# A change to a kernel

A Trainium2 kernel in raw Bass. Each change is traced through the code before it is run; then its result is given, and at the end why.

## The inputs

From the reference program:

~~~python
D_MODEL = 1024
BATCH = 1
SEQ = 1024
DEPTH = 1
HEAD_DIM = 64
N_Q_HEADS = 8
N_KV_HEADS = 2
Q_PER_KV = N_Q_HEADS // N_KV_HEADS
ATTN_WIDTH = N_Q_HEADS * HEAD_DIM
KV_WIDTH = N_KV_HEADS * HEAD_DIM
WINDOW = 128
ATTN_BLOCK = WINDOW
CONV_WIDTH = D_MODEL // 2
CONV_KERNEL = 31
MIX_WIDTH = ATTN_WIDTH + CONV_WIDTH
IN_WIDTH = ATTN_WIDTH + 2 * KV_WIDTH + 2 * CONV_WIDTH
N_EXPERTS = 32
TOP_K = 4
D_EXPERT = D_MODEL
SWIGLU_LIMIT = 7.0
SWIGLU_ALPHA = 1.702
EXPERT_BLOCK = 128
RMS_EPS = 1e-5
LN_EPS = 1e-5
kernel_name = "hymba_conformer_swa_sink_moe"
_drawn_inputs = setup_inputs
def setup_inputs(seed: int = 0) -> dict:
    key = jax.random.key(seed)
    ks = jax.random.split(key, 24)
    f32 = jnp.float32
    def nrm(k, shape, scale):
        return jax.random.normal(k, shape, f32) * scale
    L = DEPTH
    return {
        "x": nrm(ks[0], (BATCH, SEQ, D_MODEL), 1.0),
        "g_mix": 1.0 + nrm(ks[1], (L, D_MODEL), 0.02),
        "w_in": nrm(ks[2], (L, D_MODEL, IN_WIDTH), D_MODEL ** -0.5),
        "b_in": nrm(ks[3], (L, IN_WIDTH), 0.02),
        "sinks": nrm(ks[4], (L, N_Q_HEADS), 0.5),
        "w_dw": nrm(ks[5], (L, CONV_KERNEL, CONV_WIDTH), CONV_KERNEL ** -0.5),
        "b_dw": nrm(ks[6], (L, CONV_WIDTH), 0.02),
        "ln_g": 1.0 + nrm(ks[7], (L, CONV_WIDTH), 0.02),
        "ln_b": nrm(ks[8], (L, CONV_WIDTH), 0.02),
        "g_attn_out": 1.0 + nrm(ks[9], (L, ATTN_WIDTH), 0.02),
        "g_conv_out": 1.0 + nrm(ks[10], (L, CONV_WIDTH), 0.02),
        "w_out": nrm(ks[11], (L, MIX_WIDTH, D_MODEL), MIX_WIDTH ** -0.5),
        "b_out": nrm(ks[12], (L, D_MODEL), 0.02),
        "g_ffn": 1.0 + nrm(ks[13], (L, D_MODEL), 0.02),
        "w_router": nrm(ks[14], (L, D_MODEL, N_EXPERTS), D_MODEL ** -0.5),
        "b_router": nrm(ks[15], (L, N_EXPERTS), 0.01),
        "w1": nrm(ks[16], (L, N_EXPERTS, D_MODEL, 2 * D_EXPERT), D_MODEL ** -0.5),
        "b1": nrm(ks[17], (L, N_EXPERTS, 2 * D_EXPERT), 0.02),
        "w2": nrm(ks[18], (L, N_EXPERTS, D_EXPERT, D_MODEL), D_EXPERT ** -0.5),
        "b2": nrm(ks[19], (L, N_EXPERTS, D_MODEL), 0.02),
        "g_final": 1.0 + nrm(ks[20], (D_MODEL,), 0.02),
    }
def setup_inputs(seed=0):
    import zlib
    import numpy as np
    out = dict(_drawn_inputs(seed))
    spreads = {}
    factors = {'sinks': 4.76, 'b_router': 2.713, 'b1': 6.849, 'b2': 7.955, 'g_final': 2.95}
    for name, (base, spread) in spreads.items():
        noise = np.random.default_rng([zlib.crc32(name.encode()), seed]).standard_normal(out[name].shape)
        drawn = base * np.exp(spread * noise) if base else spread * noise
        out[name] = __import__('jax').numpy.asarray(drawn.astype(out[name].dtype))
    for name, factor in factors.items():
        out[name] = (out[name] * factor).astype(out[name].dtype)
    return out
~~~

## The kernel

This version passes the check below. Parts that the changes do not touch are left out, as marked.

~~~python
import concourse.bass as bass
from concourse import mybir
from contextlib import ExitStack
F32 = mybir.dt.float32
F16 = mybir.dt.float16
BF16 = mybir.dt.bfloat16
U32 = mybir.dt.uint32
I32 = mybir.dt.int32
ALU = mybir.AluOpType
ACT = mybir.ActivationFunctionType
AXX = mybir.AxisListType.X
P = 128
SEQ = 1024
D = 1024
T = SEQ // P
KC = D // P
# ... lines 17 to 19 left out
CT = CW // P
TAPS = 31
NE, TOPK = 32, 4
HALF = 512
UNIT = KC * HALF
KV_UNIT = KC * 256
RING = 3
MIX_UNITS = 6
W1_UNITS, W2_UNITS = 4, 2
ITEM_UNITS = W1_UNITS + W2_UNITS
ITEM_ROWS = 256
WIDTHS = (64, 96, 128, 160, 192, 224, 256)
ITEMS = NE + SEQ * TOPK // ITEM_ROWS
# ... lines 33 to 38 stand in the diff
W_SCALE, X_SCALE = 64.0, 16.0
Z_SCALE = W_SCALE * X_SCALE
LIMIT, ALPHA = 7.0, 1.702
EPS = 1e-5
SCORE_SCALE = HD ** -0.5
OUT_SCALE = X_SCALE * D ** 0.5
PARAMS = {}
_at = 0
for _name, _n in (("b_gate", CT), ("b_a", CT), ("b_q", GROUP), ("b_k", 1), ("w_dw", CT * TAPS), ("b_dw", CT),
                  ("ln_g", CT), ("ln_b", CT), ("g_attn", CT), ("g_conv", CT), ("sinks", HEADS)):
    PARAMS[_name] = (_at, _at + _n)
    _at += _n
N_PARAMS = _at
# ... lines 52 to 59 left out
def hymba_layer_kernel(nc, x, w_units, w_kv, params, rows, b_v, b_router, w_router, b1, b2, consts, table0, zeros, out):
    h_rows = nc.dram_tensor("h_rows", (SEQ + SPARE, D), F32, kind="Internal").ap()
    y_rows = nc.dram_tensor("y_rows", (SEQ + SPARE, D), F32, kind="Internal").ap()
    table = nc.dram_tensor("slot_table", (NE * SEQ, 2), U32, kind="Internal").ap()
    ctx = ExitStack()
    with ctx:
        def sem(name):
            return ctx.enter_context(nc.semaphore(name))
# ... lines 68 to 70 left out
        KB = 256
        arena = ctx.enter_context(nc.sbuf_tensor("arena", [P, 111 * KB + 192], F32))
        ps = ctx.enter_context(nc.psum_tensor("ps", [P, 8, HALF], F32))
        def view(word, shape, dt=F32):
            n = 1
            for s in shape:
                n *= s
            words = n * (4 if dt in (F32, U32, I32) else 2) // 4
            v = arena[:, int(word):int(word) + words]
            if dt != F32:
                v = v.bitcast(dt)
            if len(shape) == 2:
                v = v.rearrange("p (a b) -> p a b", a=shape[0])
            if len(shape) == 3:
                v = v.rearrange("p (a b c) -> p a b c", a=shape[0], b=shape[1])
            return v
        A, B, C, DD, G, E, K = 0, 32 * KB, 56 * KB, 65 * KB, 81 * KB, 93 * KB, 101 * KB
        u_hi = view(A, (KC, SEQ), F16)
        u_lo = view(A + 16 * KB, (KC, SEQ), F16)
        q_t = view(B, (GROUP, SEQ))
        k_t = view(B + 16 * KB, (SEQ,))
        v_sb = view(B + 20 * KB, (T, P))
        cu = [view(C, (TAPS - 1 + SEQ,)), view(C + TAPS - 1 + SEQ, (TAPS - 1 + SEQ,)),
              view(G, (TAPS - 1 + SEQ,)), view(G + TAPS - 1 + SEQ, (TAPS - 1 + SEQ,))]
        conv = view(DD, (CT, SEQ))
        tap_part = view(G + 2 * (TAPS - 1 + SEQ), (2, SEQ - DVE_TOKENS))
        x_in = view(G, (2, D))
        xn = view(G + 8 * KB, (D,))
        g_mix = view(E, (D,))
        band_f = view(E + 4 * KB, (2 * P,))
        sg = view(E, (2, HALF))
        mix_hi = view(A, (2 * CT, SEQ), F16)
        mix_lo = view(A + 16 * KB, (2 * CT, SEQ), F16)
        prob = view(G, (2, GROUP, 2 * P))
# ... lines 105 to 112 stand in the diff
        ht_lo = view(G + 10 * KB, (KC, P), F16)
        b2_sb = view(E, (D,))
        wr = view(E + 4 * KB, (KC * NE,))
        wr_hi = view(E + 5 * KB, (KC, NE), F16)
        wr_lo = view(E + 5.5 * KB, (KC, NE), F16)
        xg = view(A, (2, D))
        xt_hi = view(A + 8 * KB, (KC, ITEM_ROWS), F16)
        xt_lo = view(A + 12 * KB, (KC, ITEM_ROWS), F16)
        act_hi = view(A + 16 * KB, (KC, ITEM_ROWS), F16)
        act_lo = view(A + 20 * KB, (KC, ITEM_ROWS), F16)
        y_sb = view(A + 24 * KB, (2, D))
        b1_sb = view(C, (2 * KC, NE))
        g_top = view(C + 2 * KB, (KC, NE))
# ... lines 126 to 129 left out
        glu = view(DD, (2, ITEM_ROWS))
        lin = view(DD + 2 * KB, (2, ITEM_ROWS))
        sig = view(DD + 4 * KB, (2, ITEM_ROWS))
        gs = view(DD + 6 * KB, (2, ITEM_ROWS))
        act = view(DD + 8 * KB, (2, ITEM_ROWS))
        idx_all = view(DD + 10 * KB, (ITEMS, 2, 2), U32)
        idx_g = view(DD + 11 * KB, (2, 2), U32)
        idx_s = view(DD + 11 * KB + 4, (2, 2), U32)
        fin = view(B, (6, D))
        g_final = view(G, (D,))
# ... lines 140 to 160 left out
        rs = small((2, HALF))
        neg_sinks = small((HEADS,))
        ss1, rs1, ss2, rs2, ss3, rs3 = (small((T,)) for _ in range(6))
# ... lines 164 to 179 left out
        slots = view(DD + 13 * KB, (T, TOPK), U32)
        pay = view(DD + 13 * KB + 32, (T, TOPK * 2), U32)
        mb = view(DD + 13 * KB + 96, (T, NE), BF16)
        gt_sb = view(E + 7.5 * KB, (P,))
        cnt, xe, st, en = (small((1,)) for _ in range(4))
        itm = view(DD + 14 * KB, (4, ITEMS))
        mt, rr, t1 = (view(DD + 15 * KB + 64 * i, (EXTRA,)) for i in range(3))
        items = view(DD + 12 * KB, (4, ITEMS), I32)
        W_LAST = 3 * ITEMS
        raw_full = [sem(f"raw_full{s}") for s in range(RING)]
        hi_done, lo_dve, lo_pool, raw_scaled = sem("hi_done"), sem("lo_dve"), sem("lo_pool"), sem("raw_scaled_pool")
        c_in, g_in, xin = sem("consts_loaded"), sem("g_mix_loaded"), [sem("x_loaded0"), sem("x_loaded1")]
        step_pool, step_dve = sem("waits_passed_pool"), sem("waits_passed_dve")
        setup, eps_p = sem("setup_pool"), sem("eps_added")
        setup_d = sem("setup_dve")
        x_sq, x_rs, x_nd, x_tr, u_hd, u_ld = (sem(n) for n in ("x_squared", "x_rstd", "x_normed", "x_transposed", "u_hi_done", "u_lo_done"))
        proj, ev_a, ev_d = sem("proj_done"), sem("proj_read_act"), sem("proj_read_dve")
        tap_d, tap_p, tap_m = sem("taps_dve"), sem("taps_pool"), sem("tap_products_pool")
        mean_pe, sub_d, vsq_a, var_pe, ve_d, root_a, rstd_d = (sem(n) for n in ("mean_done", "centred", "centred_squared", "var_done", "var_copied", "root_done", "rstd_done"))
        y_d, sgm_a, z_p, s_d, csq_a, ms_pe, mse_d, m_d, mhi_a, mlo_p = (sem(n) for n in (
# ... lines 200 to 210 stand in the diff
        b1_in, b1_t, idx_in, lists_ready, clr = sem("b1_loaded"), sem("b1_tables"), sem("lists_loaded"), sem("lists_ready"), sem("expert_cleared")
        used, xt_ready, xt_hd, t_done = (sem(n) for n in ("units_used", "xt_ready", "xt_hi_done", "rows_transposed"))
        ig, is_, xg_in = sem("idx_gather"), sem("idx_scatter"), [sem("rows_gathered0"), sem("rows_gathered1")]
        dch, sig_a, ahi_a, yd, ysc = sem("dve_expert_step"), sem("sigmoid_done"), sem("act_hi_done"), sem("y_done"), [sem("y_scattered0"), sem("y_scattered1")]
        f_in = [sem(f"final_loaded{i}") for i in range(6)]
        gf_in, f_sq, f_rs, f_d, f_st = (sem(n) for n in ("g_final_loaded", "final_squared", "final_rstd", "final_done", "final_stored"))
        block = ctx.enter_context(nc.Block())
        def unit_cols(u):
            return KV_UNIT if u == 3 else UNIT
        def proj_reader(n):
            if n < 16:
                c, r = n // 4, n % 4
                return (ev_a, 2 * c + r + 1) if r < 2 else (ev_d, 2 * c + r - 1)
            return (ev_a, 8 + n - 15) if n < 26 else (ev_d, 8 + n - 25)
        def wait_mix_unit_used(e, u):
            e.wait_ge(*((proj, (8, 16, 24, 28)[u]) if u < 4 else (out_pe, 2 * T)))
# ... lines 227 to 238 left out
        def split_lo(e, slot, a, b, done):
            e.scalar_tensor_tensor(out=wlo[:, slot, a:b], in0=raw[:, slot, a:b], scalar=W_SCALE,
                                   in1=whi[:, slot, a:b], op0=ALU.mult, op1=ALU.subtract).then_inc(done, 1)
        def mixer_split(e, u):
            slot, n = u % RING, unit_cols(u)
            if u >= RING:
                wait_mix_unit_used(e, u - RING)
            if e is act_engine[0]:
                e.wait_ge(raw_full[slot], 16 * (u // RING + 1))
                split_hi(e, u, slot, n)
            else:
                e.wait_ge(hi_done, u + 1)
                cut = DVE_SPLIT * n // UNIT
                if e is dve_engine[0]:
                    split_lo(e, slot, 0, cut, lo_dve)
# ... lines 254 to 259 stand in the diff
            e.wait_ge(used, i * ITEM_UNITS + (v - 2))
            e.wait_ge(raw_full[v % RING], i * 32 + 16 * (3 + v // RING))
            split_hi(e, v, v % RING, UNIT)
        def item_lo_dve(e, i, v):
            e.wait_ge(hi_done, i * ITEM_UNITS + (MIX_UNITS + v + 1))
            split_lo(e, v % RING, 0, DVE_SPLIT, lo_dve)
        def item_lo_pool(e, i, v):
            e.wait_ge(hi_done, i * ITEM_UNITS + (MIX_UNITS + v + 1))
            after_waits(e)
            split_lo_pool(e, i * ITEM_UNITS + (MIX_UNITS + v + 1), v % RING, DVE_SPLIT, UNIT)
        DCH0 = 8
        CLIPPED, MADE, SPLIT = (4, 11, 19, 27), (7, 15, 23, 31), (12, 20, 28, 32)
        items_flat = items.rearrange("p a b -> p (a b)")
        N_CONST_DMAS = 16 * 5
        @block.sync
        def _(e):
# ... lines 276 to 296 left out
            e.dma_start(h_rows[SEQ:SEQ + SPARE, :], zeros).then_inc(init, 16)
            e.dma_start(y_rows[SEQ:SEQ + SPARE, :], zeros).then_inc(init, 16)
            for u in range(3, 8):
                load_unit(u)
            e.wait_ge(ot_pe, 2 * T)
            e.wait_ge(ms_pe, 4)
            e.dma_start(b_out, rows[1]).then_inc(r_in, 16)
            e.dma_start(g_ffn, rows[2]).then_inc(r_in, 16)
            e.dma_start(b2_sb[0:NE, :], b2).then_inc(r_in, 16)
            e.dma_start(wr, w_router).then_inc(r_in, 16)
            e.wait_ge(mhi_a, 4 * CT)
            e.wait_ge(mlo_p, 4 * CT)
            e.dma_start(b1_sb.rearrange("p a b -> p (a b)"), b1).then_inc(b1_in, 16)
            def first_item(v):
# ... lines 311 to 330 stand in the diff
                        e.wait_ge(s, i * ITEM_UNITS + (MIX_UNITS + v - 2))
                    src = w_units[bass.ds(expert * ITEM_UNITS + (MIX_UNITS - 1 + v), 1)].rearrange("a p n -> p (a n)")
                    e.dma_start(raw[:, v % RING, :], src).then_inc(raw_full[v % RING], 16)
            e.wait_ge(scat, 16 * TOPK * T)
            src = table.rearrange("(x s p) w -> p x s w", p=P, s=SEQ // P)
            for blk in range(2):
                e.dma_start(idx_all[:, 0:NE, blk, :], src[:, :, blk, :]).then_inc(idx_in, 16)
            e.wait_ge(items_ready, 1)
            last_item = e.value_load(items_flat[0:1, W_LAST:W_LAST + 1], min_val=NE - 1, max_val=ITEMS - 1)
            with e.If(last_item > NE - 1):
                for k in range(NE, ITEMS):
                    row = e.value_load(items_flat[0:1, ITEMS + k:ITEMS + k + 1], min_val=0, max_val=(NE - 1) * SEQ + 3 * ITEM_ROWS)
                    src = table[bass.ds(row, ITEM_ROWS), :].rearrange("(b p) w -> p b w", p=P)
# ... lines 344 to 363 left out
            for t in range(T):
                if t >= 6:
                    e.wait_ge(f_st, 16 * (t - 5))
                e.dma_start(fin[:, t % 6, :], y_rows[t * P:(t + 1) * P, :]).then_inc(f_in[t % 6], 16)
# ... lines 368 to 375 left out
        def _(e):
# ... lines 377 to 390 left out
            for u in range(4):
                slot = u % RING
                wait_split(e, u)
                for tile in range(4 if u < 3 else 1):
                    for half in range(2):
# ... lines 396 to 398 left out
                        wide = HALF if u < 3 else 256
                        for k in range(KC):
                            at = k * wide + tile * P
                            toks = slice(half * HALF, (half + 1) * HALF)
# ... lines 403 to 417 left out
            def channel_mean(bank, src, done):
                for j in range(CT):
                    last = e.matmul(ps[:, bank, :], mean_w, src[:, j, :], start=(j == 0), stop=(j == CT - 1))
                last.then_inc(done, 1)
# ... lines 422 to 462 left out
            for h in range(2):
                channel_mean(7 - h, conv[:, :, h * HALF:(h + 1) * HALF], mean_pe)
# ... lines 465 to 481 left out
            def out_half(t, half):
                slot = (4 + half) % RING
                if t == 0:
                    wait_split(e, 4 + half)
                    e.wait_ge(mlo_p, 4 * CT)
                    e.wait_ge(exp_a, 5 * 2 * T)
                if t >= 2 and half == 0:
                    e.wait_ge(x2_d, t - 1)
                toks = slice(t * P, (t + 1) * P)
                for c in range(2 * CT):
                    at = c * HALF
                    last = product(ps[:, 2 * (t % 2) + half, :], mix_hi[:, c, toks], mix_lo[:, c, toks],
                                   whi[:, slot, at:at + HALF], wlo[:, slot, at:at + HALF], c == 0, c == 2 * CT - 1)
                last.then_inc(out_pe, 1)
            def h_t(t):
                e.wait_ge(h_d, t + 1)
# ... lines 498 to 500 left out
                else:
                    e.wait_ge(htl, t)
                for k in range(KC):
                    last = e.transpose(ps[:, 4 + k // 4, (k % 4) * P:(k % 4 + 1) * P],
                                       h_sb[:, t % 2, k * P:(k + 1) * P], cs["ident"])
                last.then_inc(tr_pe, 1)
            def router(t):
                e.wait_ge(htl, t + 1)
# ... lines 509 to 511 left out
                else:
                    e.wait_ge(rc, t)
# ... lines 514 to 516 left out
                last.then_inc(rt_pe, 1)
            def positions(t):
                e.wait_ge(ra, 11 * (t + 1))
# ... lines 520 to 522 left out
                e.transpose(ps[0:NE, 6, P:2 * P], gates_g, cs["ident"]).then_inc(gt_pe, 1)
            def gate_bias(t, half):
                e.wait_ge(rc, t + 1)
                if t == 0 and half == 0:
                    e.wait_ge(mse_d, 4)
                elif half or t:
                    e.wait_ge(acc_d, 2 * t + half)
                e.matmul(ps[:, 7, :], gt_sb[0:NE, :], b2_sb[0:NE, half * HALF:(half + 1) * HALF],
                         start=True, stop=True).then_inc(gb_pe, 1)
            e.wait_ge(r_in, 64)
# ... lines 533 to 560 left out
            def transpose_rows(i, n):
                e.wait_ge(xg_in[0], i * 16 + 32)
                e.wait_ge(xg_in[1], i * 16 + 32)
                e.wait_ge(dch, i * 32 + (DCH0 + CLIPPED[2]))
# ... lines 565 to 567 left out
            def up(u, width):
                slot, pair = u % RING, 2 * (u % 2)
                for tile in range(4):
                    for k in range(KC):
                        at = k * HALF + tile * P
# ... lines 573 to 576 left out
            def all_up(i, width):
                for u in range(W1_UNITS):
                    e.wait_ge(lo_dve, i * ITEM_UNITS + (MIX_UNITS + u + 1))
                    e.wait_ge(lo_pool, i * ITEM_UNITS + (MIX_UNITS + u + 1))
                    if u >= 2:
                        e.wait_ge(dch, i * 32 + (DCH0 + CLIPPED[u - 2]))
# ... lines 583 to 594 left out
            def down(half, blk, first, last_k):
                slot = (W1_UNITS + half) % RING
                for k in range(first, last_k):
                    at = k * HALF
                    toks = slice(blk * P, (blk + 1) * P)
                    last = product(ps[:, 4 + 2 * half + blk, :], act_hi[:, k, toks], act_lo[:, k, toks],
                                   whi[:, slot, at:at + HALF], wlo[:, slot, at:at + HALF], k == 0, k == KC - 1)
                return last
            def item(i, n_last):
# ... lines 604 to 609 left out
                for half in range(W2_UNITS):
                    e.wait_ge(lo_dve, i * ITEM_UNITS + (MIX_UNITS + W1_UNITS + half + 1))
                    e.wait_ge(lo_pool, i * ITEM_UNITS + (MIX_UNITS + W1_UNITS + half + 1))
                    if half == 0:
                        e.wait_ge(dch, i * 32 + (DCH0 + SPLIT[2]))
# ... lines 615 to 619 left out
                    if half == 0:
                        e.wait_ge(dch, i * 32 + (DCH0 + SPLIT[3]))
# ... lines 622 to 628 left out
            e.wait_ge(dch, DCH0)
# ... lines 630 to 635 left out
        def _(e):
            act_engine[0] = e
            e.wait_ge(c_in, N_CONST_DMAS)
            for t in range(T + 1):
                if t < T:
# ... lines 641 to 643 left out
                    e.activation(conv[:, t % 4, :], x_in[:, t % 2, :], ACT.Square,
                                 accum_out=ss1[:, t:t + 1]).then_inc(x_sq, 1)
# ... lines 646 to 651 left out
            for n in range(26):
# ... lines 653 to 661 left out
                elif n >= 16:
                    j = n // 2 - 8
                    if n < 24:
                        e.activation(q_t[:, j, half * HALF:(half + 1) * HALF], bank, ACT.Identity, scale=1.0 / Z_SCALE,
                                     bias=par["b_q"][:, j:j + 1]).then_inc(ev_a, 1)
                    else:
                        e.activation(k_t[:, half * HALF:(half + 1) * HALF], bank, ACT.Identity, scale=1.0 / Z_SCALE,
# ... lines 669 to 672 left out
            def centred_squares(h):
                for j in range(CT):
# ... lines 675 to 677 left out
                    e.activation(sq[:, j, :], conv[:, j, h * HALF:(h + 1) * HALF], ACT.Square).then_inc(vsq_a, 1)
            def exps(n):
# ... lines 680 to 685 left out
                for j in range(GROUP):
                    src = ps[:, 2 * (n % 2) + j // 2, (j % 2) * 2 * P + lo:(j % 2 + 1) * 2 * P]
                    e.activation(prob[:, n % 2, j, lo:2 * P], src, ACT.Exp, scale=SCORE_SCALE,
                                 bias=nm[:, n % 2, j:j + 1], accum_out=rsum[:, n % 2, j:j + 1]).then_inc(exp_a, 1)
# ... lines 690 to 694 left out
            def swish(h):
                for j in range(CT):
# ... lines 697 to 699 left out
                    e.activation(sq[:, j, :], conv[:, j, h * HALF:(h + 1) * HALF], ACT.Sigmoid,
                                 scale=par["ln_g"][:, j:j + 1], bias=par["ln_b"][:, j:j + 1]).then_inc(sgm_a, 1)
                for j in range(CT):
                    e.wait_ge(s_d, CT * h + j + 1)
                    e.activation(sq[:, j, :], conv[:, j, h * HALF:(h + 1) * HALF], ACT.Square).then_inc(csq_a, 1)
            def head_squares(h):
                e.wait_ge(og_a, 8 * (h + 1))
                e.wait_ge(ms_pe, 2 + h)
                for j in range(CT):
                    e.activation(sq[:, j, :], heads[h][:, j, :], ACT.Square).then_inc(csq_a, 1)
            def mixed_hi(i):
                h = i % 2
                root(h, 3 + i)
                for j in range(CT):
                    src = conv[:, j, h * HALF:(h + 1) * HALF] if i < 2 else heads[h][:, j, :]
                    e.wait_ge(m_d, CT * i + j + 1)
                    e.activation(mix_hi[:, j + (CT if i < 2 else 0), h * HALF:(h + 1) * HALF], src, ACT.Copy).then_inc(mhi_a, 1)
# ... lines 717 to 722 left out
            for n in range(2 * T):
# ... lines 724 to 734 left out
                if n == 8:
                    e.wait_ge(mlo_p, 2 * CT)
# ... lines 737 to 748 left out
                if n == 10:
                    mixed_hi(2)
            head_squares(1)
            mixed_hi(3)
            def h_hi(t):
                e.wait_ge(tr_pe, t + 1)
                if t:
                    e.wait_ge(rt_pe, t)
                e.activation(ht_hi, ps[:, 4:6, :].rearrange("p a (k c) -> p (a k) c", c=P), ACT.Copy, scale=X_SCALE).then_inc(hth, 1)
            for t in range(T + 1):
                if t >= 1:
                    h_hi(t - 1)
                if t < T:
# ... lines 762 to 769 stand in the diff
            mixer_split(e, 7)
            mixer_split(e, 8)
            def rows_hi(i):
                e.wait_ge(t_done, i + 1)
                e.activation(xt_hi[:, :, 0:P], ps[:, 6:8, :].rearrange("p a (k c) -> p (a k) c", c=P),
                             ACT.Copy, scale=X_SCALE).then_inc(xt_hd, 1)
            def sigmoid(i, u):
                e.wait_ge(dch, i * 32 + (DCH0 + CLIPPED[u]))
                e.activation(sig, glu, ACT.Sigmoid, scale=ALPHA / Z_SCALE).then_inc(sig_a, 1)
            def act_high(i, u):
                e.wait_ge(dch, i * 32 + (DCH0 + MADE[u]))
                e.activation(act_hi[:, 2 * u:2 * u + 2, :], act, ACT.Copy).then_inc(ahi_a, 1)
            def item(i, n_last):
                for u in range(3):
# ... lines 784 to 799 left out
            for t in range(T):
# ... lines 801 to 803 left out
                e.activation(xg[:, t % 2, :], fin[:, t % 6, :], ACT.Square, accum_out=ss3[:, t:t + 1]).then_inc(f_sq, 1)
        @block.vector
        def _(e):
# ... lines 807 to 829 left out
            def glu_tile(c):
                for half in range(2):
                    e.wait_ge(proj, 4 * c + 3 + half)
                    e.wait_ge(ev_a, 2 * c + half + 1)
                    e.scalar_tensor_tensor(out=cu[c][:, TAPS - 1 + half * HALF:TAPS - 1 + (half + 1) * HALF],
# ... lines 835 to 837 left out
            def tap(c, k):
                dst, w = conv[:, c, 0:DVE_TOKENS], par["w_dw"][:, c * TAPS + k:c * TAPS + k + 1]
                src = cu[c][:, k:k + DVE_TOKENS]
                if k == 0:
                    ins = e.tensor_scalar(dst, src, w, par["b_dw"][:, c:c + 1], ALU.mult, ALU.add)
                else:
                    e.wait_ge(tap_d, c * TAPS + k)
                    ins = e.scalar_tensor_tensor(out=dst, in0=src, scalar=w, in1=dst, op0=ALU.mult, op1=ALU.add)
                ins.then_inc(tap_d, 1)
# ... lines 847 to 858 left out
            def centre(h):
                e.wait_ge(mean_pe, h + 1)
                for j in range(CT):
                    c = conv[:, j, h * HALF:(h + 1) * HALF]
# ... lines 863 to 876 left out
            def plus_eps(src_done, k, bank, h, done):
                e.wait_ge(src_done, k)
                e.tensor_scalar(rs[:, h, :], ps[:, bank, :], EPS, None, ALU.add).then_inc(done, 1)
# ... lines 880 to 883 left out
            def ln_and_swish(h):
                for j in range(CT):
                    c = conv[:, j, h * HALF:(h + 1) * HALF]
                    e.tensor_tensor(c, c, rs[:, h, :], ALU.mult).then_inc(y_d, 1)
                for j in range(CT):
                    c = conv[:, j, h * HALF:(h + 1) * HALF]
                    e.wait_ge(z_p, CT * h + j + 1)
                    e.tensor_tensor(c, c, sq[:, j, :], ALU.mult).then_inc(s_d, 1)
            def branch_norm(i):
# ... lines 893 to 896 left out
                for j in range(CT):
                    c = conv[:, j, h * HALF:(h + 1) * HALF] if i < 2 else heads[h][:, j, :]
# ... lines 899 to 927 left out
                if n + 2 < 2 * T:
                    row_max(n + 2)
                if n == 0:
                    ln_and_swish(0)
                if n == 2:
                    branch_norm(0)
                    ln_and_swish(1)
                if n == 4:
                    branch_norm(1)
                if n == 10:
                    branch_norm(2)
            branch_norm(3)
            mixer_split(e, 6)
# ... lines 941 to 952 stand in the diff
                src = ps[:, 4:6, :].rearrange("p a (k c) -> p (a k) c", c=P)
                e.scalar_tensor_tensor(out=ht_lo, in0=src, scalar=X_SCALE, in1=ht_hi, op0=ALU.mult, op1=ALU.subtract).then_inc(htl, 1)
            def route(t):
                k = 11 * t
                def step(ins, n):
                    ins.then_inc(ra, 1)
                    e.wait_ge(ra, k + n)
                e.wait_ge(rt_pe, t + 1)
                step(e.scalar_tensor_tensor(out=lg, in0=ps[:, 6, 0:NE], scalar=1.0 / Z_SCALE, in1=br_sb, op0=ALU.mult, op1=ALU.add), 1)
                step(e.max(mx8, lg), 2)
                step(e.max_index(ix8, mx8, lg), 3)
                step(e.tensor_copy(ixf, ix8[:, 0:TOPK]), 4)
                step(e.tensor_scalar(nm0, mx8[:, 0:1], -1.0, None, ALU.mult), 5)
                step(e.tensor_tensor(oh[:, t % 2, :, :], cs["iota"].unsqueeze(1).to_broadcast([P, TOPK, NE]),
# ... lines 967 to 972 stand in the diff
                step(e.tensor_scalar(gates, ex, rse, None, ALU.mult), 9)
                step(e.tensor_tensor(gk, oh[:, t % 2, :, :], gates.unsqueeze(2).to_broadcast([P, TOPK, NE]), ALU.mult), 10)
                if t:
                    e.wait_ge(gt_pe, t)
                step(e.tensor_reduce(gates_g, gk.rearrange("p k e -> p e k"), AXX, ALU.add), 11)
            def place(t):
                def step(ins, n):
                    ins.then_inc(rb, 1)
                    e.wait_ge(rb, 4 * t + n)
                e.wait_ge(gt_pe, t + 1)
                step(e.tensor_tensor(posb, ps[:, 6, NE:2 * NE], cs["base"], ALU.add), 1)
                step(e.tensor_tensor(gk, oh[:, t % 2, :, :], posb.unsqueeze(1).to_broadcast([P, TOPK, NE]), ALU.mult), 2)
                step(e.tensor_reduce(slf, gk, AXX, ALU.add), 3)
                step(e.tensor_copy(slots[:, t, :], slf), 4)
                if t:
                    e.wait_ge(gb_pe, 2 * t)
# ... lines 989 to 995 stand in the diff
                if 3 <= t:
                    add_bias(t - 3, 0)
                if 1 <= t <= T:
                    h_low(t - 1)
                if 2 <= t <= T + 1:
# ... lines 1001 to 1015 stand in the diff
                if 1 <= t <= T:
# ... lines 1017 to 1022 stand in the diff
            q = slice(0, NE)
            e.wait_ge(cnt_pe, 1)
            step(e.tensor_copy(cnt[q], ps[q, 6, 2 * P:2 * P + 1]), 1)
            step(e.tensor_scalar(xe[q], cnt[q], float(ITEM_ROWS), None, ALU.is_gt), 2)
            step(e.scalar_tensor_tensor(out=xe[q], in0=cnt[q], scalar=2.0 * ITEM_ROWS, in1=xe[q], op0=ALU.is_gt, op1=ALU.add), 3)
            step(e.scalar_tensor_tensor(out=xe[q], in0=cnt[q], scalar=3.0 * ITEM_ROWS, in1=xe[q], op0=ALU.is_gt, op1=ALU.add), 4)
            e.wait_ge(st_pe, 1)
            step(e.tensor_copy(st[q], ps[q, 6, 2 * P + 2:2 * P + 3]), 5)
            step(e.tensor_tensor(en[q], st[q], xe[q], ALU.add), 6)
            step(e.tensor_scalar(mt[q], cs["extra"][q], st[q], None, ALU.is_ge), 7)
            step(e.scalar_tensor_tensor(out=mt[q], in0=cs["extra"][q], scalar=en[q], in1=mt[q], op0=ALU.is_lt, op1=ALU.mult), 8)
            step(e.tensor_scalar(rr[q], cs["extra"][q], st[q], 1.0, ALU.subtract, ALU.add), 9)
            step(e.tensor_scalar(itm[q, 0, NE:ITEMS], mt[q], cs["e"][q], None, ALU.mult), 10)
            step(e.tensor_copy(itm[q, 0, 0:NE], cs["item_e"][q, 0:NE]), 11)
            step(e.tensor_scalar(t1[q], rr[q], float(ITEM_ROWS), cs["e_row"][q], ALU.mult, ALU.add), 12)
            step(e.tensor_tensor(itm[q, 1, NE:ITEMS], t1[q], mt[q], ALU.mult), 13)
            step(e.tensor_copy(itm[q, 1, 0:NE], cs["item_row"][q, 0:NE]), 14)
            step(e.tensor_scalar(t1[q], rr[q], -float(ITEM_ROWS), cnt[q], ALU.mult, ALU.add), 15)
            step(e.tensor_tensor(itm[q, 2, NE:ITEMS], t1[q], mt[q], ALU.mult), 16)
            step(e.tensor_scalar(itm[q, 2, 0:NE], cs["eye"][q], cnt[q], None, ALU.mult), 17)
            step(e.tensor_scalar(itm[q, 3, :], cs["item_e"][q], 0.0, xe[q], ALU.mult, ALU.add), 18)
            e.wait_ge(row_pe, 1)
            row = ps[0:1, 7, 0:4 * ITEMS]
            step(e.tensor_copy(items_flat[0:1, 0:2 * ITEMS], row[:, 0:2 * ITEMS]), 19)
            step(e.tensor_scalar(items_flat[0:1, 2 * ITEMS:3 * ITEMS], row[:, 2 * ITEMS:3 * ITEMS], float(ITEM_ROWS), None, ALU.min), 20)
            e.tensor_scalar(items_flat[0:1, 3 * ITEMS:4 * ITEMS], row[:, 3 * ITEMS:4 * ITEMS], float(NE - 1), None, ALU.add).then_inc(items_ready, 1)
            mixer_split(e, 7)
            e.wait_ge(dch, DCH0)
# ... lines 1051 to 1069 left out
            def clip(i, u, expert, w):
                e.wait_ge(used, i * ITEM_UNITS + (u + 1))
                e.wait_ge(dch, i * 32 + (DCH0 + (MADE[u - 1] if u else 0)))
                for p in range(2):
                    bank, j = 2 * (u % 2) + p, 2 * u + p
                    e.tensor_scalar(glu[:, p, 0:w], ps[:, bank, 0:w], g_top[:, j, bass.ds(expert, 1)],
                                    g_add[:, j, bass.ds(expert, 1)], ALU.min, ALU.add).then_inc(dch, 1)
                    e.tensor_scalar(lin[:, p, 0:w], ps[:, bank, ITEM_ROWS:ITEM_ROWS + w], l_top[:, j, bass.ds(expert, 1)],
                                    l_low[:, j, bass.ds(expert, 1)], ALU.min, ALU.max).then_inc(dch, 1)
            def make(i, u, expert, w):
                e.wait_ge(sig_a, i * 4 + (u + 1))
                e.scalar_tensor_tensor(out=gs[:, :, 0:w], in0=glu[:, :, 0:w], scalar=X_SCALE / Z_SCALE ** 2, in1=sig[:, :, 0:w],
                                       op0=ALU.mult, op1=ALU.mult).then_inc(dch, 1)
                e.wait_ge(dch, i * 32 + (DCH0 + MADE[u] - 2))
                for p in range(2):
                    e.scalar_tensor_tensor(out=act[:, p, 0:w], in0=lin[:, p, 0:w], scalar=l_add[:, 2 * u + p, bass.ds(expert, 1)],
                                           in1=gs[:, p, 0:w], op0=ALU.add, op1=ALU.mult).then_inc(dch, 1)
            def act_low(i, u, w):
                e.wait_ge(ahi_a, i * 4 + (u + 1))
                e.tensor_tensor(act_lo[:, 2 * u:2 * u + 2, 0:w], act[:, :, 0:w], act_hi[:, 2 * u:2 * u + 2, 0:w],
                                ALU.subtract).then_inc(dch, 1)
            def output(i, half, w):
# ... lines 1092 to 1096 left out
                for blk in reversed(range(w // P)):
                    last = e.tensor_scalar(y_sb[:, blk, half * HALF:(half + 1) * HALF], ps[:, 4 + 2 * half + blk, :], gate[blk],
# ... lines 1099 to 1143 left out
        def _(e):
# ... lines 1145 to 1153 left out
            def rstd(dst, src, k):
                e.tensor_scalar(dst, src, D * EPS, 0.0, ALU.add, ALU.add).then_inc(eps_p, 1)
# ... lines 1156 to 1165 left out
            e.tensor_copy(before_b, cs["before"]).then_inc(setup, 1)
# ... lines 1167 to 1191 left out
            def affine(h):
                for j in range(CT):
                    c = conv[:, j, h * HALF:(h + 1) * HALF]
                    e.wait_ge(sgm_a, CT * h + j + 1)
                    e.tensor_scalar(c, c, par["ln_g"][:, j:j + 1], par["ln_b"][:, j:j + 1], ALU.mult, ALU.add).then_inc(z_p, 1)
            def mixed_lo(i):
                h = i % 2
                for j in range(CT):
                    src = conv[:, j, h * HALF:(h + 1) * HALF] if i < 2 else heads[h][:, j, :]
                    at = j + (CT if i < 2 else 0)
                    e.wait_ge(mhi_a, CT * i + j + 1)
                    e.tensor_tensor(mix_lo[:, at, h * HALF:(h + 1) * HALF], src, mix_hi[:, at, h * HALF:(h + 1) * HALF],
                                    ALU.subtract).then_inc(mlo_p, 1)
# ... lines 1205 to 1215 left out
                if n == 4:
                    mixed_lo(1)
                if n == 10:
                    mixed_lo(2)
            mixed_lo(3)
            mixer_split(e, 6)
            e.wait_ge(r_in, 64)
            e.tensor_scalar(g_ffn, g_ffn, D ** 0.5, 0.0, ALU.mult, ALU.add).then_inc(setup, 1)
            e.tensor_scalar(wr_hi.rearrange("p a b -> p (a b)"), wr, W_SCALE, 0.0, ALU.mult, ALU.add).then_inc(setup, 1)
            e.wait_ge(setup, 12)
            token = pay.rearrange("p t (k w) -> p t k w", w=2)
            e.tensor_copy(token[:, :, :, 0], cs["token"].unsqueeze(2).to_broadcast([P, T, TOPK])).then_inc(setup, 1)
            e.tensor_scalar(wr, wr, W_SCALE, 0.0, ALU.mult, ALU.add).then_inc(setup, 1)
# ... lines 1229 to 1236 stand in the diff
                if t == 0:
                    e.wait_ge(init, 48)
                for k in range(TOPK):
# ... lines 1240 to 1252 stand in the diff
                    e.tensor_scalar(g_top, bg, -Z_SCALE, LIMIT * Z_SCALE, ALU.mult, ALU.add).then_inc(b1_t, 1)
                    e.tensor_scalar(g_add, bg, Z_SCALE, 0.0, ALU.mult, ALU.add).then_inc(b1_t, 1)
                    e.tensor_scalar(l_top, bl, -Z_SCALE, LIMIT * Z_SCALE, ALU.mult, ALU.add).then_inc(b1_t, 1)
                    e.tensor_scalar(l_low, bl, -Z_SCALE, -LIMIT * Z_SCALE, ALU.mult, ALU.add).then_inc(b1_t, 1)
                    e.tensor_scalar(l_add, bl, Z_SCALE, Z_SCALE, ALU.mult, ALU.add).then_inc(b1_t, 1)
                if t >= 2:
                    store_slots(t - 2)
            mixer_split(e, 7)
            e.wait_ge(items_ready, 1)
            last_item = e.value_load(items_flat[0:1, W_LAST:W_LAST + 1], min_val=NE - 1, max_val=ITEMS - 1)
            e.wait_ge(lists_ready, 1)
            def gather(blk, rows=P):
                e.indirect_dma_start(xg[0:rows, blk, :], None, h_rows, bass.IndirectOffsetOnAxis(ap=idx_g[0:rows, blk, 0:1], axis=0)).then_inc(xg_in[blk], 16)
            def scatter(blk, rows=P):
                e.indirect_dma_start(y_rows, bass.IndirectOffsetOnAxis(ap=idx_s[0:rows, blk, 0:1], axis=0), y_sb[0:rows, blk, :], None,
# ... lines 1268 to 1286 left out
                e.wait_ge(yd, i * 2 + 2)
                after_waits(e)
                scatter(0)
                with e.If(n > P):
                    scatter(1)
                with e.Else():
                    scatter(1, FEW)
            def item(i, n_last):
                n = e.value_load(items_flat[0:1, bass.ds(i + 2 * ITEMS, 1)], min_val=0, max_val=ITEM_ROWS)
                if not n_last:
                    n_next = e.value_load(items_flat[0:1, bass.ds(i + (2 * ITEMS + 1), 1)], min_val=0, max_val=ITEM_ROWS)
                    e.wait_ge(t_done, i + 1)
                    after_waits(e)
                    fetch_rows(i + 1, n_next)
# ... lines 1301 to 1310 stand in the diff
            scatter(0, FEW)
            scatter(1, FEW)
            with e.Fori(0, last_item) as i:
                item(i, False)
            item(last_item, True)
            e.wait_ge(gf_in, 16)
            e.tensor_scalar(g_final, g_final, D ** 0.5, 0.0, ALU.mult, ALU.add).then_inc(f_rs, 1)
            for t in range(T):
                e.wait_ge(f_sq, t + 1)
                rstd(rs3[:, t:t + 1], ss3[:, t:t + 1], 2 * T + t + 1).then_inc(f_rs, 1)
def _constants(np):
    c = np.zeros((P, N_CONSTS), np.float32)
    def put(name, a):
# ... lines 1324 to 1347 left out
def kernel(**inputs):
# ... lines 1349 to 1361 left out
    units = [chunks(m) for m in (glu_cols[0], glu_cols[1], q_cols, wo[:, :HALF], wo[:, HALF:])]
    up = w1.reshape(NE, KC, P, W1_UNITS, 2, P, 2).transpose(0, 3, 2, 1, 4, 6, 5).reshape(NE, W1_UNITS, P, UNIT)
    down = w2.reshape(NE, KC, P, W2_UNITS, HALF).transpose(0, 3, 2, 1, 4).reshape(NE, W2_UNITS, P, UNIT)
# ... lines 1365 to 1376 left out
    rows = np.stack([np.broadcast_to(v, (P, D)) for v in (a["g_mix"][0], a["b_out"][0], a["g_ffn"][0], a["g_final"])])
# ... lines 1378 to 1380 left out
    arrays = {
# ... lines 1382 to 1384 left out
        "zeros": np.zeros((SPARE, D), np.float32),
# ... lines 1386 to 1389 left out
    out = nc.dram_tensor("out", (SEQ, D), F32, kind="ExternalOutput").ap()
    hymba_layer_kernel(nc, *args, out)
    r = run(nc, [arrays], core_ids=[0])
    return r.results[0]["out"].reshape(1, SEQ, D)
~~~

## The check

Each version is built for the chip and then run in the instruction-level simulator with its race detector on. The run must end, and the outputs must be finite and agree with the reference within bounds. A version can fail by a data race, a semaphore race, a deadlock, NaN or inf, wrong values, a read of memory that it has not written, or a refusal by the build. The simulator fills memory that was never written with NaN and refuses most reads of bytes that still belong to an earlier tile. The race detector takes semaphore waits and drains, with what follows from them, as order. Queue order serves between TensorE's matmuls and transposes, except in the row-tile case below; on another engine it does not order a compute instruction's write after an earlier compute instruction's read, whatever the distance. It also counts as data races, when nothing orders them, two engines on one PSUM bank and 32-partition quadrant, reads included; two matmuls from different row tiles of one tiling mode into one bank and quadrant; and two Pool instructions in which different Q7 cores both read or both write the same 16 partitions, the cores being counted from each operand's start partition. A wait on an engine's compute instruction covers its earlier compute instructions. Most reads of SBUF or PSUM bytes last written under another tensor's name are refused, padding included.

## Change 1, to the kernel above

~~~diff
--- before.py
+++ after.py
@@ -33,6 +33,7 @@
 EXTRA = ITEMS - NE
 DVE_TOKENS = 832
 GLU_EVERY = 18
+XR = 6
 FEW = 16
 SPARE = ITEM_ROWS
 DVE_SPLIT = 2304
@@ -105,8 +106,8 @@
         prob_t = view(G + 8 * KB, (2, HALF))
         sq = view(E, (CT, HALF))
         heads = [view(C, (CT, HALF)), view(DD, (CT, HALF))]
-        xr = view(B, (4, D))
-        h_sb = view(B + 16 * KB, (2, D))
+        xr = view(B, (XR, D))
+        h_sb = view(DD, (2, D))
         b_out = view(G, (D,))
         g_ffn = view(G + 4 * KB, (D,))
         ht_hi = view(G + 8 * KB, (KC, P), F16)
@@ -200,11 +201,12 @@
             "ln_scaled", "swish_sigmoid", "ln_affine", "swish_done", "branch_squared", "meansq_done", "meansq_copied", "branch_normed", "mix_hi_done", "mix_lo_done"))
         sc_pe, mx_d, nm_d, dsk_d, exp_a, den_d, rden_d, pn_p, pt_pe, pta, ptd, ot_pe, og_a = (sem(n) for n in (
             "scores_done", "row_max", "neg_max", "sink_shift", "exp_done", "denominator", "rden", "probs_normed", "probs_transposed", "prob_t_act", "prob_t_dve", "heads_done", "heads_read"))
-        r_in, xr_in, xb_p, out_pe, x2_d, x2sq, rs2_p, h_d, h_st, tr_pe, hth, htl = (sem(n) for n in (
-            "route_consts", "xr_loaded", "xb_done", "out_done", "x2_done", "x2_squared", "x2_rstd", "h_done", "h_stored", "h_transposed", "ht_hi_done", "ht_lo_done"))
-        xr_s = [sem(f"xr_loaded{i}") for i in range(4)]
-        rt_pe, ra, ea, gt_pe, rc, gb_pe, acc_d, acc_st, scat = (sem(n) for n in (
-            "router_done", "route_step", "gate_exp", "gates_transposed", "gates_t_copied", "gate_bias_done", "acc_done", "acc_stored", "slots_stored"))
+        r_in, xr_in, xb_p, out_pe, x2_d, x2sq, rs2_p, h_d, tr_pe, hth, htl = (sem(n) for n in (
+            "route_consts", "xr_loaded", "xb_done", "out_done", "x2_done", "x2_squared", "x2_rstd", "h_done", "h_transposed", "ht_hi_done", "ht_lo_done"))
+        h_st, acc_st = [sem(f"h_stored{i}") for i in range(2)], [sem(f"acc_stored{i}") for i in range(XR)]
+        xr_s = [sem(f"xr_loaded{i}") for i in range(XR)]
+        rt_pe, ra, ea, gt_pe, rc, gb_pe, acc_d, scat = (sem(n) for n in (
+            "router_done", "route_step", "gate_exp", "gates_transposed", "gates_t_copied", "gate_bias_done", "acc_done", "slots_stored"))
         rb = sem("slot_step")
         init = sem("tables_initialised")
         cnt_pe, it_d, st_pe, row_pe, items_ready = (sem(n) for n in ("counts_done", "item_step", "starts_done", "item_rows_done", "items_ready"))
@@ -254,6 +256,9 @@
                 else:
                     split_lo_pool(e, u + 1, slot, cut, n)
         act_engine, dve_engine, pool_engine = [None], [None], [None]
+        def all_stored(e, slots):
+            for s, done in enumerate(slots):
+                e.wait_ge(done, 16 * len(range(s, T, len(slots))))
         def after_waits(e):
             e.sem_inc(step_pool if e is pool_engine[0] else step_dve, 1)
         def item_hi(e, i, v):
@@ -311,20 +316,24 @@
                 for s in (hi_done, lo_dve, lo_pool):
                     e.wait_ge(s, MIX_UNITS + v - 2)
                 e.dma_start(raw[:, v % RING, :], w_units[MIX_UNITS - 1 + v]).then_inc(raw_full[v % RING], 16)
+            def load_residual(t):
+                if t >= XR:
+                    e.wait_ge(acc_st[t % XR], 16 * (t // XR))
+                e.dma_start(xr[:, t % XR, :], x[t * P:(t + 1) * P, :]).then_inc(xr_s[t % XR], 16)
+            load_residual(0)
+            load_residual(1)
             for t in range(T + 3):
-                if t < T:
-                    if t >= 4:
-                        e.wait_ge(acc_st, 16 * (t - 3))
-                    e.dma_start(xr[:, t % 4, :], x[t * P:(t + 1) * P, :]).then_inc(xr_s[t % 4], 16)
+                if t + 2 < T:
+                    load_residual(t + 2)
                 if 1 <= t <= T:
                     e.wait_ge(h_d, t)
-                    e.dma_start(h_rows[(t - 1) * P:t * P, :], h_sb[:, (t - 1) % 2, :]).then_inc(h_st, 16)
+                    e.dma_start(h_rows[(t - 1) * P:t * P, :], h_sb[:, (t - 1) % 2, :]).then_inc(h_st[(t - 1) % 2], 16)
                 if t == T:
                     first_item(2)
                     first_item(3)
                 if t >= 3:
                     e.wait_ge(acc_d, 2 * (t - 2))
-                    e.dma_start(y_rows[(t - 3) * P:(t - 2) * P, :], xr[:, (t - 3) % 4, :]).then_inc(acc_st, 16)
+                    e.dma_start(y_rows[(t - 3) * P:(t - 2) * P, :], xr[:, (t - 3) % XR, :]).then_inc(acc_st[(t - 3) % XR], 16)
             def item_weights(i, expert, first=0):
                 for v in range(first, ITEM_UNITS):
                     for s in (hi_done, lo_dve, lo_pool):
@@ -762,8 +771,8 @@
                     e.wait_ge(x2_d, t + 1)
                     if t >= 2:
                         e.wait_ge(tr_pe, t - 1)
-                        e.wait_ge(h_st, 16 * (t - 1))
-                    e.activation(h_sb[:, t % 2, :], xr[:, t % 4, :], ACT.Square, accum_out=ss2[:, t:t + 1]).then_inc(x2sq, 1)
+                        e.wait_ge(h_st[t % 2], 16 * (t // 2))
+                    e.activation(h_sb[:, t % 2, :], xr[:, t % XR, :], ACT.Square, accum_out=ss2[:, t:t + 1]).then_inc(x2sq, 1)
                 if t >= 1:
                     e.wait_ge(ra, 11 * (t - 1) + 5)
                     e.activation(ex, mx8[:, 0:TOPK], ACT.Exp, bias=nm0, accum_out=se).then_inc(ea, 1)
@@ -941,12 +950,12 @@
             def residual(t):
                 e.wait_ge(out_pe, 2 * (t + 1))
                 e.wait_ge(xb_p, t + 1)
-                c = xr[:, t % 4, :]
+                c = xr[:, t % XR, :]
                 e.scalar_tensor_tensor(out=c, in0=ps[:, 2 * (t % 2):2 * (t % 2) + 2, :].rearrange("p a b -> p (a b)"),
                                        scalar=1.0 / Z_SCALE, in1=c, op0=ALU.mult, op1=ALU.add).then_inc(x2_d, 1)
             def normed(t):
                 e.wait_ge(rs2_p, t + 1)
-                e.scalar_tensor_tensor(out=h_sb[:, t % 2, :], in0=xr[:, t % 4, :], scalar=rs2[:, t:t + 1], in1=g_ffn,
+                e.scalar_tensor_tensor(out=h_sb[:, t % 2, :], in0=xr[:, t % XR, :], scalar=rs2[:, t:t + 1], in1=g_ffn,
                                        op0=ALU.mult, op1=ALU.mult).then_inc(h_d, 1)
             def h_low(t):
                 e.wait_ge(hth, t + 1)
@@ -967,6 +976,11 @@
                                      ixf.unsqueeze(2).to_broadcast([P, TOPK, NE]), ALU.is_equal), 6)
                 with nc.allow_low_precision(reason="zeros and ones"):
                     step(e.tensor_reduce(mb[:, t, :], oh[:, t % 2, :, :].rearrange("p k e -> p e k"), AXX, ALU.add), 7)
+            def route_gates(t):
+                k = 11 * t
+                def step(ins, n):
+                    ins.then_inc(ra, 1)
+                    e.wait_ge(ra, k + n)
                 e.wait_ge(ea, t + 1)
                 step(e.reciprocal(rse, se), 8)
                 gates = pay[:, t, :].rearrange("p (k w) -> p k w", w=2)[:, :, 1].bitcast(F32)
@@ -989,7 +1003,7 @@
                 e.tensor_copy(gt_sb[0:NE, :], ps[0:NE, 6, P:2 * P]).then_inc(rc, 1)
             def add_bias(t, half):
                 e.wait_ge(gb_pe, 2 * t + half + 1)
-                c = xr[:, t % 4, half * HALF:(half + 1) * HALF]
+                c = xr[:, t % XR, half * HALF:(half + 1) * HALF]
                 e.tensor_tensor(c, c, ps[:, 7, :], ALU.add).then_inc(acc_d, 1)
             e.wait_ge(b1_t, 1)
             for t in range(T + 3):
@@ -1001,15 +1015,13 @@
                     place(t - 2)
                 if 3 <= t:
                     add_bias(t - 3, 1)
-                if t == 1:
-                    e.wait_ge(mlo_p, 4 * CT)
-                    for a in (glu, lin, act):
-                        e.memset(a, 0.0).then_inc(dch, 1)
                 if t == T:
                     for a in (xt_hi, xt_lo, act_hi):
                         e.memset(a, 0.0).then_inc(dch, 1)
                 if t == T + 1:
-                    for a in (act_lo, y_sb):
+                    e.wait_ge(tr_pe, T)
+                    all_stored(e, h_st)
+                    for a in (act_lo, y_sb, glu, lin, act):
                         e.memset(a, 0.0).then_inc(dch, 1)
                 if t < T:
                     residual(t)
@@ -1017,6 +1029,8 @@
                     route(t - 1)
                 if t < T:
                     normed(t)
+                if 1 <= t <= T:
+                    route_gates(t - 1)
             def step(ins, n):
                 ins.then_inc(it_d, 1)
                 e.wait_ge(it_d, n)
@@ -1229,8 +1243,8 @@
             e.wait_ge(setup, 14)
             e.tensor_tensor(wr_lo.rearrange("p a b -> p (a b)"), wr, wr_hi.rearrange("p a b -> p (a b)"), ALU.subtract).then_inc(b1_t, 1)
             def residual_bias(t):
-                e.wait_ge(xr_s[t % 4], 16 * (t // 4 + 1))
-                c = xr[:, t % 4, :]
+                e.wait_ge(xr_s[t % XR], 16 * (t // XR + 1))
+                c = xr[:, t % XR, :]
                 e.tensor_tensor(c, c, b_out, ALU.add).then_inc(xb_p, 1)
             def store_slots(t):
                 e.wait_ge(rb, 4 * (t + 1))
@@ -1240,13 +1254,12 @@
                     e.indirect_dma_start(table, bass.IndirectOffsetOnAxis(ap=slots[:, t, k:k + 1], axis=0),
                                          pay[:, t, 2 * k:2 * k + 2], None).then_inc(scat, 16)
             residual_bias(0)
-            residual_bias(1)
             for t in range(T + 2):
                 if t < T:
                     e.wait_ge(x2sq, t + 1)
                     rstd(rs2[:, t:t + 1], ss2[:, t:t + 1], T + t + 1).then_inc(rs2_p, 1)
-                if t + 2 < T:
-                    residual_bias(t + 2)
+                if t + 1 < T:
+                    residual_bias(t + 1)
                 if t == 1:
                     e.wait_ge(b1_in, 16)
                     bg, bl = b1_sb[:, 0:KC, :], b1_sb[:, KC:2 * KC, :]
@@ -1301,10 +1314,10 @@
                 for v in range(2, 6 if n_last else 8):
                     item_lo_pool(e, i, v)
                 scatter_rows(i, n, i * 16 + 16)
-            e.wait_ge(h_st, 16 * T)
+            all_stored(e, h_st)
             e.wait_ge(out_pe, 2 * T)
             fetch_rows(0)
-            e.wait_ge(acc_st, 16 * T)
+            all_stored(e, acc_st)
             e.tensor_copy(idx_s.rearrange("p a b -> p (a b)"), idx_all[:, 0, :, :].rearrange("p b w -> p (b w)")).then_inc(is_, 1)
             e.wait_ge(is_, 1)
             e.wait_ge(dch, DCH0)
~~~

### Trace

1. The diff, in order.
   - `XR = 6` is new.
   - `xr` grows from 4 to 6 rows at B. `h_sb` moves from B + 16 KB to DD.
   - `h_st` becomes 2 semaphores, `acc_st` 6, `xr_s` 6. The two name tuples shrink.
   - `all_stored` is new.
   - Sync: `load_residual`, with loads two tiles ahead. Stores use per-slot semaphores.
   - ACT: the square waits on `h_st[t % 2]`.
   - DVE: `% XR` indices; `route` is cut after step 7, and `route_gates` runs after `normed`.
   - DVE: the memsets of `glu`, `lin`, `act` go from t = 1 to t = T+1; `wait_ge(mlo_p, 4 * CT)` is dropped.
   - Pool: `residual_bias` runs one tile ahead; the final waits become `all_stored`.

2. Names and space. The first tuple has 11 targets and 11 strings, the second 8 and 8. Printed semaphores total about 130, against the 256 on the core, of which some are reserved. `xr` is 6·1024 words = 24 KB, B to 56 KB, which is exactly C. `h_sb` is 8 KB, DD to DD + 8 KB. The arena does not grow.

3. Do the new `xr` rows 4 and 5 land on live data? They cover `k_t` (B + 16 KB) and `v_sb` (B + 20 KB). Sync passes `e.wait_ge(ot_pe, 2 * T)` before any load, so the last head matmuls are done. Scores precede the head matmuls on PE. Closed. Every `xr` row is written by its DMA before `residual_bias` reads it.

4. Does `h_sb` at DD land on live `heads[1]`, which has exactly the same 8 KB? Its last readers are `mixed_hi(3)` on ACT and `mixed_lo(3)` on Pool. The first write is Square(0) on ACT, after `x2_d >= 1`. That follows `residual(0)`, which waits `out_pe >= 2`. `out_half(0, 0)` waits `mlo_p >= 4 * CT`, and each `mlo_p` follows its `mhi_a`. The chain of waits covers every reader and `branch_norm(3)`'s writes.

5. The removed `mlo_p` wait also stood before `route(0)`, which writes `mb` at DD + 13 KB, inside `conv`. In DVE order `residual(0)` at t = 0 comes first, with the same `out_pe` chain through `mlo_p = 16`. So `mb`, `slots` and `act` remain ordered after the convolution's readers.

6. `h_sb` reuse by slot. At t = 2 ACT waits `tr_pe >= 1` and `h_st[0] >= 16`: tile 0 transposed and stored. At t = 3, `h_st[1] >= 16`: tile 1. At t = 7, `h_st[1] >= 48`: tiles 1, 3, 5. The store of tile t cannot be issued before the store of t-2 completed, since `h_d` for t comes after the square that waited. One DMA per semaphore is in flight, so a partial count cannot satisfy a wait.

7. `xr` reuse. Sync loads 0 and 1, then t+2 at trip t.
   - At t = 4, `load_residual(6)` waits `acc_st[0] >= 16`; the store of tile 0 was issued at t = 3, after `acc_d >= 2`.
   - At t = 5, tile 7 waits `acc_st[1] >= 16`, issued at t = 4.
   
   Both sources precede the wait in Sync's own order. The completed store follows `add_bias(0, 1)`, which on DVE follows `normed(0)`, which follows ACT's square through `x2sq` and `rs2_p`. No reader of slot 0 is left. `xr_s[0] >= 32` for tile 6 is 16·(6//6 + 1), correct.

8. Could Pool or DVE now wait in a ring? `residual(1)` needs `xb_p >= 2`, from Pool trip 0 after `rstd(0)`, which needs `x2sq >= 1`; Square(0) needs only `residual(0)`. Middle: `residual_bias(6)` is in Pool trip 5 and needs load 6, whose source is DVE trip 3. Pool trip 5 starts after `store_slots(2)` in trip 4, which needs `place(2)`, in DVE trip 4. `residual(6)` is in DVE trip 6. Last: load 7 needs `acc_d >= 4`, DVE trip 4, while `residual_bias(7)` is in Pool trip 6. The chains traced here lead from each `residual` back to earlier DVE trips.

9. The routing split. In DVE trip t: `residual(t)`, steps 1–7 of t-1, `normed(t)`, steps 8–11. `normed(t)` needs `rs2_p >= t + 1`, hence Square(t), which ACT issues before it waits `ra >= 11(t-1) + 5` for the exponential. Square(t) needs `tr_pe >= t - 1`, store t-2, and `h_hi(t - 1)` ahead of it, needing `tr_pe >= t` and `rt_pe >= t - 1`; `h_d = t` came in trip t-1. None needs `ra = 11t`. `route_gates(t - 1)` recomputes k = 11(t-1), so step 8 waits k + 8 after step 7 left k + 7. At t = T no `normed` runs and the gates follow directly.

10. Shared scratch across the split. `ex`, `se` of tile t are rewritten only after `ra >= 11t + 5`, past step 11 of t-1. `mx8` and `nm0` are rewritten by the next route, after `ea >= t` was taken. `gk` is used by `place(t - 2)` earlier in the trip and by `place(t - 1)` in the next, each behind self-waits. `normed` touches none of these.

11. PSUM bank 6 under the split. Step 1 still reads after `rt_pe`; `positions(t)` still waits `ra >= 11(t + 1)`, now met by `route_gates`. `place(t)` waits `gt_pe`, and `router(t)` waits `rc >= t`. Delaying steps 8–11 delays PE's writes only. The PE loop, lines 533 to 560, is left out; on the printed waits nothing `normed(t)` needs lies behind `positions(t - 1)`, unless that loop puts it before `out_half(t)`, which `residual(t)` needed already.

12. The moved memsets. `glu` and `lin` occupy DD to DD + 4 KB, `h_sb` row 0. DVE waits `tr_pe >= 8` and `h_st[0]`, `h_st[1] >= 64` (tiles 0,2,4,6 and 1,3,5,7). Sync issues tile 7's store at t = 8, needing `h_d >= 8`, from DVE trip 7, and Sync's previous wait `acc_d >= 10` comes from DVE trip 7 too. No cycle. `dch` still totals 3 + 5 = 8 = DCH0, so `clip`, `sigmoid` and Pool's waits keep their values.

13. Does an item read uncovered bytes there? ACT's sigmoid reads all of `glu`, memset. `sig` is written whole; `gs` is read only over `0:w` as written. ACT's `act` copy reads memset bytes. `sig` and `gs` over row 1 are written after `dch` past 8, hence after `h_st[1] >= 64`.

14. Pool's ends. `all_stored(e, acc_st)` waits 32, 32, 16, 16, 16, 16: tiles 0 and 6, 1 and 7, then 2 to 5. That matches eight stores, before any scatter into `y_rows`. `fin` takes the same 24 KB as `xr`; it loads the scattered rows, though the waits in lines 344 to 363 are left out.

15. Forecast: no step gives a failure. The riskiest access is the square and `normed` into `h_sb` over `heads[1]`, and `glu`/`lin` over `h_sb` afterwards; the first closes by `out_pe` behind `mlo_p >= 4 * CT`, the second by `e.wait_ge(tr_pe, T)` with `all_stored(e, h_st)`. The residual doubt is hidden scratch in DD to DD + 8 KB or an unseen use of the renamed semaphores.

Verdict before the run: it passes the check (chance of passing: 88 in 100).

### Result

The version passed the check.

## Why change 1 passed

A near version failed with a semaphore race:

~~~text
SemaphoreRace: Activation (I-9456) waits for semaphore $166 h_stored >= 16, which can be met by SP (I-107) (incremented it to 16) and also by SP (I-110) (incremented it to 32): on hardware the wait may pass after either.
~~~

From that version to this one (the hunks that bear on the fault; 5 others are left out):

~~~diff
--- before.py
+++ after.py
@@ -202,9 +202,10 @@
         sc_pe, mx_d, nm_d, dsk_d, exp_a, den_d, rden_d, pn_p, pt_pe, pta, ptd, ot_pe, og_a = (sem(n) for n in (
             "scores_done", "row_max", "neg_max", "sink_shift", "exp_done", "denominator", "rden", "probs_normed", "probs_transposed", "prob_t_act", "prob_t_dve", "heads_done", "heads_read"))
-        r_in, xr_in, xb_p, out_pe, x2_d, x2sq, rs2_p, h_d, h_st, tr_pe, hth, htl = (sem(n) for n in (
-            "route_consts", "xr_loaded", "xb_done", "out_done", "x2_done", "x2_squared", "x2_rstd", "h_done", "h_stored", "h_transposed", "ht_hi_done", "ht_lo_done"))
+        r_in, xr_in, xb_p, out_pe, x2_d, x2sq, rs2_p, h_d, tr_pe, hth, htl = (sem(n) for n in (
+            "route_consts", "xr_loaded", "xb_done", "out_done", "x2_done", "x2_squared", "x2_rstd", "h_done", "h_transposed", "ht_hi_done", "ht_lo_done"))
+        h_st, acc_st = [sem(f"h_stored{i}") for i in range(2)], [sem(f"acc_stored{i}") for i in range(XR)]
         xr_s = [sem(f"xr_loaded{i}") for i in range(XR)]
-        rt_pe, ra, ea, gt_pe, rc, gb_pe, acc_d, acc_st, scat = (sem(n) for n in (
-            "router_done", "route_step", "gate_exp", "gates_transposed", "gates_t_copied", "gate_bias_done", "acc_done", "acc_stored", "slots_stored"))
+        rt_pe, ra, ea, gt_pe, rc, gb_pe, acc_d, scat = (sem(n) for n in (
+            "router_done", "route_step", "gate_exp", "gates_transposed", "gates_t_copied", "gate_bias_done", "acc_done", "slots_stored"))
         rb = sem("slot_step")
         init = sem("tables_initialised")
@@ -324,5 +328,5 @@
                 if 1 <= t <= T:
                     e.wait_ge(h_d, t)
-                    e.dma_start(h_rows[(t - 1) * P:t * P, :], h_sb[:, (t - 1) % 2, :]).then_inc(h_st, 16)
+                    e.dma_start(h_rows[(t - 1) * P:t * P, :], h_sb[:, (t - 1) % 2, :]).then_inc(h_st[(t - 1) % 2], 16)
                 if t == T:
                     first_item(2)
@@ -768,5 +772,5 @@
                     if t >= 2:
                         e.wait_ge(tr_pe, t - 1)
-                        e.wait_ge(h_st, 16 * (t - 1))
+                        e.wait_ge(h_st[t % 2], 16 * (t // 2))
                     e.activation(h_sb[:, t % 2, :], xr[:, t % XR, :], ACT.Square, accum_out=ss2[:, t:t + 1]).then_inc(x2sq, 1)
                 if t >= 1:
~~~

The most fragile place is the reuse of `h_sb` by two stores in flight. `Square(2)` overwrites row 0, so it must know that the store of tile 0 has finished. Square(0) and Square(1) have no store wait, so Sync can issue the store of tile 1 (after `e.wait_ge(h_d, t)`) while that of tile 0 still runs.

In the near version both stores raised one `h_st`, and Activation waited for `16 * (t - 1)`, which is 16 at t = 2. The message names that wait, `h_stored >= 16`, met by SP I-107 or I-110. They are likely the stores of tiles 0 and 1.

Here the store ends in `.then_inc(h_st[(t - 1) % 2], 16)` and ACT waits `e.wait_ge(h_st[t % 2], 16 * (t // 2))`. The next increment of `h_st[0]` is tile 2's store, which needs `h_d >= 3`, thus `normed(2)`, thus Square(2), which stands behind the wait.

The deciding rule is the message's. The Trainium skill's DMA page gives its basis: engines of one DMA finish independently, so two DMAs on one semaphore can fill a count together.

The passing kernel before had the same shared `h_st` and wait.

On a chip. No chip run of this version is shown, and a pass in the simulator leaves that open.

The trace in hindsight. The forecast was right. Step 6 decided it: it ran the per-slot counts (16 at t = 2 and t = 3, 48 at t = 7) and showed that a slot's next store follows the square that waited. Step 7 did the same for `acc_st`.



Step 11 rested in part on the left-out PE loop, and step 14 on left-out waits before `fin`. The pass settles, for the simulator, step 15's two doubts: hidden scratch in DD to DD + 8 KB and an unseen use of the renamed semaphores. It also settles step 11's doubt about a ring through PE.

To carry over. When a loop over DMA stores is reordered so that two can be in flight, check for each intermediate wait that every later store that raises the same semaphore is ordered after that wait or after the completion of the stores that it counts.
